# A change to a kernel

A Trainium2 kernel in Tile for eight cores. Each change is traced through the code before it is run; then its result is given, and at the end why.

## The inputs

From the reference program:

~~~python
D_MODEL = 1024
BATCH = 1
SEQ = 2048
DEPTH = 1
HEAD_DIM = 64
MIX_WIDTH = D_MODEL
FOURIER_WIDTH = MIX_WIDTH // 2
ATTN_WIDTH = MIX_WIDTH - FOURIER_WIDTH
N_FOURIER_GROUPS = FOURIER_WIDTH // HEAD_DIM
N_SLOTS = ATTN_WIDTH // HEAD_DIM
DILATED_CONFIGS = ((128, 1), (512, 4), (2048, 16))
N_CFG = len(DILATED_CONFIGS)
N_ATTN_HEADS = N_SLOTS * N_CFG
QKV_WIDTH = N_ATTN_HEADS * HEAD_DIM
IN_WIDTH = 2 * FOURIER_WIDTH + 3 * QKV_WIDTH + ATTN_WIDTH
SPLIT_POINTS = tuple(int(p) for p in np.cumsum([FOURIER_WIDTH, FOURIER_WIDTH, QKV_WIDTH, QKV_WIDTH, QKV_WIDTH]))
NORM_EPS = 1e-6
MASK_VALUE = -1e30
kernel_name = "hymba_fnet_longnet_encoder_block"
_drawn_inputs = setup_float32
def setup_float32(seed: int = 0) -> dict:
    key = jax.random.key(0)
    ks = jax.random.split(key, 7)
    x = jax.random.normal(ks[0], (BATCH, SEQ, D_MODEL), jnp.float32)
    norm_w = 1.0 + 0.02 * jax.random.normal(ks[1], (D_MODEL,), jnp.float32)
    w_in = jax.random.normal(ks[2], (D_MODEL, IN_WIDTH), jnp.float32) * D_MODEL ** -0.5
    q_norm_w = 1.0 + 0.02 * jax.random.normal(ks[3], (N_ATTN_HEADS, HEAD_DIM), jnp.float32)
    k_norm_w = 1.0 + 0.02 * jax.random.normal(ks[4], (N_ATTN_HEADS, HEAD_DIM), jnp.float32)
    w_fourier = jax.random.normal(ks[5], (N_FOURIER_GROUPS, HEAD_DIM, HEAD_DIM), jnp.float32) * HEAD_DIM ** -0.5
    w_out = jax.random.normal(ks[6], (MIX_WIDTH, D_MODEL), jnp.float32) * MIX_WIDTH ** -0.5
    return {"x": x, "norm_w": norm_w, "w_in": w_in, "q_norm_w": q_norm_w,
            "k_norm_w": k_norm_w, "w_fourier": w_fourier, "w_out": w_out}
def setup_float32(seed=0):
    import zlib
    import numpy as np
    out = dict(_drawn_inputs(seed))
    spreads = {}
    factors = {'norm_w': 5.991, 'q_norm_w': 8.0, 'k_norm_w': 8.0}
    for name, (base, spread) in spreads.items():
        noise = np.random.default_rng([zlib.crc32(name.encode()), seed]).standard_normal(out[name].shape)
        drawn = base * np.exp(spread * noise) if base else spread * noise
        out[name] = __import__('jax').numpy.asarray(drawn.astype(out[name].dtype))
    for name, factor in factors.items():
        out[name] = (out[name] * factor).astype(out[name].dtype)
    return out
def setup_inputs():
    return {k: jnp.asarray(v).astype(jnp.bfloat16) for k, v in setup_float32(0).items()}
~~~

## The kernel

This version passes the check below.

~~~python
import math
import ml_dtypes
import numpy as np
import concourse.bass as bass
from concourse import mybir
from concourse.libnrt import PhysicalAddress
from concourse.replica_groups import get_dma_mask_from_physical, logical_to_physical_core_id
BF = mybir.dt.bfloat16
FH = mybir.dt.float16
F32 = mybir.dt.float32
ACT = mybir.ActivationFunctionType
OP = mybir.AluOpType
GROUPS = [list(range(8))]
NEG = -1e30
def input_shard_spec():
    return {}
def _tables():
    p = np.arange(128)
    t = {}
    q = np.arange(128)[:, None]
    k = np.arange(256)[None, :] - 64
    rel = np.abs(k - q)
    bias = np.zeros((8, 128, 1664), np.float32)
    for s in range(8):
        for c, dil in enumerate((1, 4)):
            for v in range(3):
                b = np.where(rel <= 64, -(2.0 ** -(s + 1)) * dil * rel, NEG)
                if v == 1:
                    b[:, :64] = NEG
                if v == 2:
                    b[:, 192:] = NEG
                bias[s, :, c * 768 + v * 256:c * 768 + (v + 1) * 256] = b
        r3 = np.abs(q - np.arange(128)[None])
        bias[s, :, 1536:1664] = np.where(r3 <= 64, -(2.0 ** -(s + 1)) * 16 * r3, NEG)
    t["bias"] = bias
    cols = []
    at = {}
    def add(name, a):
        at[name] = (sum(c.shape[1] for c in cols), a.shape[1])
        cols.append(a.astype(np.float32))
    eye = np.eye(128)
    add("eye", eye)
    add("pair", ((p % 64)[:, None] == (p % 64)[None]) / 1024.0)
    add("ones", np.kron(np.eye(2), np.ones((64, 64))) / 64.0)
    add("f1m", (p // 16)[:, None] == np.arange(8)[None])
    add("f1r", (p % 16)[:, None] == np.arange(16)[None])
    add("f2m", (p // 4)[:, None] == np.arange(32)[None])
    add("f2r", (p % 4)[:, None] == np.arange(4)[None])
    add("b1m", (p % 8)[:, None] == np.arange(8)[None])
    add("b1r", (p // 8)[:, None] == np.arange(16)[None])
    add("b2m", (p % 32)[:, None] == np.arange(32)[None])
    add("b2r", (p // 32)[:, None] == np.arange(4)[None])
    kl, r = p // 16, p % 16
    k2, klc = p // 8, p % 8
    same = kl[:, None] == klc[None]
    ang = 2 * np.pi * r[:, None] * k2[None] / 16
    add("bc", np.cos(ang) * same)
    add("bs", np.sin(ang) * same)
    c64 = np.arange(64)
    a64 = 2 * np.pi * np.outer(c64, c64) / 64
    dd = np.zeros((128, 128))
    dd[:64, :64] = np.cos(a64)
    dd[:64, 64:] = -np.sin(a64)
    add("dd", dd)
    t["const"] = np.concatenate(cols, 1)
    t["at"] = at
    i = np.arange(128)
    ft = np.zeros((128, 16, 2, 128))
    for r_ in range(16):
        a = 2 * np.pi * ((16 * i + r_)[:, None] * i[None]) / 2048
        ft[:, r_, 0] = np.cos(a)
        ft[:, r_, 1] = np.sin(a)
    t["ft"] = ft
    return t
def kernel(tc, ins, outs):
    nc = tc.nc
    x = ins["x"][0]
    out = outs[0][0]
    w_in, w_out = ins["w_in"], ins["w_out"]
    T = _tables()
    bf = ml_dtypes.bfloat16
    d_bias = nc.inline_tensor(T["bias"].astype(bf), name="c_bias")
    d_const = nc.inline_tensor(T["const"].astype(bf), name="c_const")
    d_ft = nc.inline_tensor(T["ft"].astype(bf), name="c_ft")
    at = T["at"]
    ncst = T["const"].shape[1]
    d_turn = nc.dram_tensor("d_turn", [128, 16, 128], BF)
    d_v = nc.dram_tensor("d_v", [2560, 128], BF)
    with tc.sbuf_pool(name="sb", bufs=1) as sb, tc.sbuf_pool(name="wk", bufs=2) as wk, \
            tc.psum_pool(name="ps", bufs=3) as ps, tc.psum_pool(name="ps1", bufs=1) as ps1, \
            tc.psum_pool(name="ps2", bufs=2) as ps2:
        nc.scalar.add_instruction(mybir.InstLoadActFuncSet(
            name=nc.get_next_instruction_name(), engine=mybir.EngineType.Activation, act_func_set_id=6))
        x0 = sb.tile([128, 4, 1024], BF, name="x0", tag="P")
        cst = sb.tile([128, ncst], BF, name="cst")
        def load_x0(t, eng):
            eng.dma_start(out=x0[:, t, :], in_=x[t * 128:(t + 1) * 128, :])
        load_x0(0, nc.sync)
        load_x0(1, nc.scalar)
        nc.scalar.dma_start(out=cst[:, 0:256], in_=d_const[:, 0:256])
        pid = nc.sync.partition_id()
        def mm(*a, **k):
            tc.keep_in_program_order(nc.tensor.matmul(*a, **k))
        def keep(ins):
            tc.keep_in_program_order(ins)
        def tp(*a):
            tc.keep_in_program_order(nc.tensor.transpose(*a))
        xo = sb.tile([128, 4, 512], BF, name="xo")
        xv = x.rearrange("(j c i) (h f) -> c j h i f", j=4, c=8, h=2)
        def load_x(j):
            nc.sync.dma_start(out=xo[:, j, :], in_=xv[bass.ds(pid, 1), j].rearrange("a h i f -> (a h) i f"))
        load_x(1)
        load_x0(2, nc.sync)
        load_x0(3, nc.scalar)
        nwr = sb.tile([8, 128], BF, name="nwr")
        nc.scalar.dma_start(out=nwr[:], in_=ins["norm_w"].rearrange("(k p) -> k p", p=128))
        def C(name):
            a, n = at[name]
            return cst[:, a:a + n]
        eye = C("eye")
        def load_w(tile, slot, g):
            nc.sync.dma_start(
                out=tile[:, :, slot * 64:(slot + 1) * 64],
                in_=w_in.rearrange("(k p) f -> p k f", p=128)[:, :, bass.ds(pid * 64 + g * 512, 64)],
            )
        wt = {n: sb.tile([128, 8, 128], BF, name="w" + n) for n in "ABCG"}
        wv = sb.tile([128, 8, 256], BF, name="wv")
        bias = sb.tile([128, 1664], BF, name="bias")
        for i, g in enumerate((2, 3, 5, 6, 4, 7)):
            load_w(wt["ABC"[i // 2]], i % 2, g)
            if i == 1:
                nc.sync.dma_start(out=cst[:, 256:ncst], in_=d_const[:, 256:ncst])
            if i in (1, 3):
                load_x(2 + i // 2)
        hwr = sb.tile([1, 6, 64], BF, name="hwr")
        for i, n in enumerate(("q_norm_w", "k_norm_w")):
            nc.sync.dma_start(out=hwr[0:1, 3 * i:3 * i + 3, :], in_=ins[n].rearrange("(c s) d -> s c d", c=3)[bass.ds(pid, 1)])
        nc.sync.dma_start(out=bias[:], in_=d_bias[bass.ds(pid, 1), :, :].rearrange("a p f -> (a p) f"))
        def load_rest(after):
            load_x(0)
            for t in (wv[0:1, 0, 0:256:64], wt["G"][0:1, 0, 0:128:64], ft[0:1, 0, 0, 0:1], wfg[0:1, 0:1], zero[0:1, 0, 0:1]):
                nc.vector.tensor_copy(out=t, in_=after.to_broadcast([1, t.shape[1]]))
            for a in (0, 2304):
                nc.sync.dma_start(out=d_v[a:a + 256, :].rearrange("(a p) c -> p a c", p=128), in_=zero[:])
            for i, g in enumerate((8, 9, 10, 0)):
                load_w(wv, i, g)
            load_w(wt["G"], 0, 1)
            load_w(wt["G"], 1, 11)
            nc.sync.dma_start(out=ft[:], in_=d_ft[:, :, :, :])
            nc.sync.dma_start(out=wfg[:], in_=ins["w_fourier"][bass.ds(pid, 1), :, :].rearrange("a p f -> (a p) f"))
        wfg = sb.tile([64, 64], BF, name="wfg")
        zero = sb.tile([128, 2, 128], BF, name="zero")
        nc.gpsimd.memset(zero[:], 0.0)
        ft = sb.tile([128, 16, 2, 128], BF, name="ft", tag="t8")
        qk = sb.tile([128, 2048 + 2 * 2560 + 4096], FH, name="qk", tag="qk")
        q12 = qk[:, 0:2048]
        k1 = qk[:, 2048:4608]
        k2 = qk[:, 4608:7168]
        q3 = qk[:, 7168:9216]
        k3 = qk[:, 9216:11264]
        nc.vector.memset(qk[:, 2048:7168], 0.0)
        nc.vector.memset(k3[64:128, :], 0.0)
        V1 = sb.tile([128, 17, 128], BF, name="V1")
        V2 = sb.tile([128, 20, 128], BF, name="V2")
        VU = sb.tile([128, 16, 192], BF, name="VU")
        V3 = VU[:, :, 0:128]
        U = VU[:, :, 128:192]
        eps = sb.tile([128, 1], F32, name="eps")
        nc.vector.memset(eps[:], 1e-6)
        one = sb.tile([1, 1], BF, name="one")
        nc.vector.memset(one[:], 1.0)
        nw = sb.tile([128, 8], F32, name="nw")
        hn = sb.tile([128, 4, 8, 512], FH, name="hn", tag="t32")
        pair = sb.tile([128, 128], F32, name="pair")
        ss = sb.tile([128, 4], F32, name="ss")
        rs = sb.tile([128, 4], F32, name="rs")
        lnx = sb.tile([128, 4], F32, name="lnx")
        mine = sb.tile([128, 4, 8, 64], FH, name="mine", tag="t4a")
        nat = sb.tile([128, 8, 2048], FH, name="nat", tag="big")
        natv = nat[:].rearrange("p k (j c t) -> p j k c t", j=4, c=8)
        cc_hn = tc.collective(replica_groups=GROUPS, shared_outs=[hn[:, 1:4]], sems=4)
        cc = cc_hn.__enter__()
        def square(j):
            sq = wk.tile([128, 512], F32, name="xsq", tag="wa")
            keep(nc.vector.tensor_tensor_reduce(
                out=sq[:], in0=xo[:, j, :], in1=xo[:, j, :], scale=1.0, scalar=0.0, op0=OP.mult, op1=OP.add,
                accum_out=ss[:, j:j + 1]))
        def normalise(j, eng=None):
            pm = ps1.tile([128, 1], F32, name="pm", tag="misc")
            mm(pm[:], lhsT=pair[:], rhs=ss[:, j:j + 1], start=True, stop=True)
            keep(nc.scalar.activation(out=lnx[:, j:j + 1], in_=pm[:], func=ACT.Ln, bias=eps[:, 0:1]))
            keep(nc.scalar.activation(out=rs[:, j:j + 1], in_=lnx[:, j:j + 1], func=ACT.Exp, scale=-0.5))
            dj = wk.tile([128, 128], FH, name="dj")
            keep((eng or nc.vector).tensor_scalar(out=dj[:], in0=eye, scalar1=rs[:, j:j + 1], scalar2=None, op0=OP.mult))
            return dj
        def flip(j, dj):
            pt = (ps if j > 1 else ps1).tile([128, 4, 128], F32, name="pt", tag="mm" if j > 1 else "misc")
            for k in range(4):
                mm(pt[:, k, :], lhsT=xo[:, j, k * 128:(k + 1) * 128], rhs=dj[:], start=(k == 0), stop=(k == 3), skip_group_check=True)
            return pt
        def send(j, pt):
            keep(nc.vector.tensor_tensor(
                out=mine[:, j].rearrange("p (h k) t -> p k h t", h=2), in0=pt[:].rearrange("p k (h t) -> p k h t", h=2),
                in1=nw[:].rearrange("p (h k) -> p k h", h=2).unsqueeze(3).to_broadcast([128, 4, 2, 64]), op=OP.mult))
            inc = cc.remote_dma_broadcast_einops(
                hn[:, j], mine[:, j].rearrange("p k t -> p (k t)"), remote_sem=cc.sems[j], repeat="R p f -> S p R f")
            cc.wait_inc(cc.sems[j], inc, acquire=[hn[:, j]])
        sa = sb.tile([128, 4], F32, name="sa")
        sd = sb.tile([128, 4], F32, name="sd")
        s4 = sb.tile([128, 4], F32, name="s4")
        dg = sb.tile([128, 4, 128], FH, name="dg")
        pw = ps1.tile([128, 8], F32, name="pw", tag="misc")
        mm(pw[:], lhsT=nwr[:], rhs=eye[0:8, 0:8], start=True, stop=True)
        keep(nc.gpsimd.tensor_copy(out=pair[:], in_=C("pair")))
        p0 = [(ps, "mm"), (ps, "mm"), (ps, "mm"), (ps2, "S"), (ps2, "S"), (ps2, "O"), (ps2, "O")]
        p0 = [p.tile([128, 512], F32, name="p0", tag=t) for p, t in p0]
        def stand(k, t):
            mm(p0[k][:, t * 128:(t + 1) * 128], lhsT=x0[:, t, k * 128:(k + 1) * 128], rhs=dg[:, t, :],
               start=(t == 0), stop=(t == 3), skip_group_check=True)
        def lay(k):
            if k % 2:
                keep(nc.scalar.activation(out=nat[:, k, 0:512], in_=p0[k][:], func=ACT.Copy, scale=nw[:, k:k + 1]))
            else:
                keep(nc.vector.tensor_scalar(out=nat[:, k, 0:512], in0=p0[k][:], scalar1=nw[:, k:k + 1], scalar2=None, op0=OP.mult))
        for t in range(4):
            c = slice(t, t + 1)
            ja = wk.tile([128, 512], F32, name="ja", tag="wb")
            keep(nc.scalar.activation(out=ja[:], in_=x0[:, t, 0:512], func=ACT.Square, accum_out=sa[:, c]))
            jd = wk.tile([128, 512], F32, name="jd", tag="wa")
            keep(nc.vector.tensor_tensor_reduce(
                out=jd[:], in0=x0[:, t, 512:1024], in1=x0[:, t, 512:1024], scale=1.0, scalar=0.0, op0=OP.mult, op1=OP.add,
                accum_out=sd[:, c]))
            keep(nc.vector.tensor_tensor(out=s4[:, c], in0=sa[:, c], in1=sd[:, c], op=OP.add))
            keep(nc.scalar.activation(out=s4[:, c], in_=s4[:, c], func=ACT.Ln, scale=1.0 / 1024, bias=eps[:, 0:1]))
            keep(nc.scalar.activation(out=s4[:, c], in_=s4[:, c], func=ACT.Exp, scale=-0.5))
            keep((nc.vector if t == 3 else nc.gpsimd).tensor_scalar(out=dg[:, t, :], in0=eye, scalar1=s4[:, c], scalar2=None, op0=OP.mult))
            if t == 1:
                square(1)
                keep(nc.vector.tensor_copy(out=nw[:], in_=pw[:]))
            for k in range(7):
                stand(k, t)
            if t == 1:
                dj = normalise(1, nc.gpsimd)
            if t == 2:
                pt = flip(1, dj)
        lay(0)
        lay(1)
        p0.append(ps.tile([128, 512], F32, name="p0", tag="mm"))
        for t in range(4):
            stand(7, t)
        lay(2)
        lay(3)
        send(1, pt)
        for k in range(4, 8):
            lay(k)
        square(2)
        for v in (V1, V2, V3):
            keep(nc.gpsimd.memset(v[:, :, 0:64], 1.0))
        hw = sb.tile([128, 3], F32, name="hw")
        def head_weights():
            ph = ps1.tile([128, 3], F32, name="ph", tag="misc")
            for a in range(3):
                for h in range(2):
                    i = (0, 1, 3, 4, 2, 5)[2 * a + h]
                    mm(ph[h * 64:(h + 1) * 64, a:a + 1], lhsT=hwr[0:1, i, :], rhs=one[:], start=True, stop=True)
            nc.vector.tensor_copy(out=hw[:], in_=ph[:])
            nc.vector.tensor_scalar(out=hw[:, 0:1], in0=ph[:, 0:1], scalar1=0.125, scalar2=None, op0=OP.mult)
            nc.vector.tensor_scalar(out=hw[0:64, 2:3], in0=ph[0:64, 2:3], scalar1=0.125, scalar2=None, op0=OP.mult)
        def hview(j):
            return hn[:, j].rearrange("p c (k t) -> p c k t", k=8)
        def order(j):
            keep(nc.vector.tensor_copy(out=natv[:, j], in_=hview(j).rearrange("p c k t -> p k c t")))
        PP = sb.tile([128, 16, 640], BF, name="PP", tag="P")
        P1, P2, P3 = PP[:, :, 0:256], PP[:, :, 256:512], PP[:, :, 512:640]
        nm = sb.tile([128, 48], F32, name="nm")
        mb = sb.tile([128, 48], BF, name="mb")
        def soft(P, col, nk, bias_at, pS, idx):
            S = wk.tile([128, 256], F32, name="S", tag="S", bufs=4)
            i = nc.vector.tensor_tensor_reduce(
                out=S[:, 0:nk], in0=pS[:, 0:nk], in1=bias[:, bias_at:bias_at + nk], scale=-1.0, scalar=3e38,
                op0=OP.add, op1=OP.min, accum_out=nm[:, col:col + 1])
            if tight:
                keep(i)
            def expo():
                i = nc.scalar.activation(out=P[:, idx, :], in_=S[:, 0:nk], func=ACT.Exp, scale=-1.0, bias=nm[:, col:col + 1])
                if tight:
                    keep(i)
            expos.append(expo)
        tight = True
        expos = []
        def exps():
            while expos:
                expos.pop(0)()
        def att1(b):
            pS = ps2.tile([128, 256], F32, name="pS", tag="S")
            mm(pS[:], lhsT=q12[:, b * 128:(b + 1) * 128], rhs=k1[:, 192 + b * 128:448 + b * 128], start=True, stop=True)
            soft(P1, b, 256, {0: 256, 15: 512}.get(b, 0), pS, b)
        def att2(j, r4):
            pS = ps2.tile([128, 256], F32, name="pS", tag="S")
            q0 = j * 512 + r4
            mm(pS[:], lhsT=q12[:, q0:q0 + 509:4], rhs=k2[:, q0:q0 + 1021:4], start=True, stop=True)
            soft(P2, 16 + j * 4 + r4, 256, 768 + {0: 256, 3: 512}.get(j, 0), pS, j * 4 + r4)
        def att3(r):
            pS = ps2.tile([128, 256], F32, name="pS", tag="S")
            mm(pS[:, 0:128], lhsT=q3[:, r::16], rhs=k3[:, r::16], start=True, stop=True)
            soft(P3, 32 + r, 128, 1536, pS, r)
        def proj(wn, j, mid=None):
            pp = ps.tile([128, 512], F32, name="pp", tag="mm")
            for k in range(8):
                if mid:
                    mid(k)
                mm(pp[:], lhsT=wt[wn][:, k, :], rhs=hview(j)[:, :, k, :] if j else nat[:, k, 0:512], start=(k == 0), stop=(k == 7))
            return pp
        ones_b = C("ones")
        def finish(j, a, pp, sq, extra=()):
            pn = ps1.tile([128, 512], F32, name="pn", tag="misc")
            mm(pn[:], lhsT=ones_b, rhs=sq[:], start=True, stop=True)
            for f in extra:
                f()
            ln = wk.tile([128, 512], F32, name="ln", tag="wb")
            keep(nc.scalar.activation(out=ln[:], in_=pn[:], func=ACT.Ln, bias=eps[:, 0:1]))
            rr = wk.tile([128, 512], F32, name="rr", tag="wc")
            keep(nc.scalar.activation(out=rr[:], in_=ln[:], func=ACT.Exp, scale=-0.5))
            t0 = j * 512
            parts = [
                [(q12[:, t0:t0 + 512], 0, 128)],
                [(k1[0:64, 256 + t0:768 + t0], 0, 64), (k2[64:128, 256 + t0:768 + t0], 64, 128)],
                [(q3[:, t0:t0 + 512], 0, 128)],
            ][a]
            for dst, lo, hi in parts:
                keep(nc.vector.scalar_tensor_tensor(
                    out=dst, in0=pp[lo:hi, :], scalar=hw[lo:hi, a:a + 1], in1=rr[lo:hi, :], op0=OP.mult, op1=OP.mult))
            if a == 2:
                nc.sync.dma_start(out=k3[0:64, t0:t0 + 512], in_=q3[64:128, t0:t0 + 512])
        todo = []
        def score():
            if todo:
                f, *args = todo.pop(0)
                f(*args)
        prev = []
        def last(extra=()):
            while prev:
                finish(*prev.pop(0), extra)
        VS = sb.tile([128, 16, 128], BF, name="VS", tag="vs")
        pv = None
        def value(i, slots):
            nonlocal pv, tight
            if i % 2 == 0:
                pv = ps2.tile([128, 2, 256], F32, name="pv", tag="O")
            for k in range(8):
                if i == 0 and k == 6:
                    last()
                    tight = False
                if k in slots:
                    score()
                    exps()
                mm(pv[:, i % 2, :], lhsT=nat[:, k, i::16], rhs=wv[:, k, :], start=(k == 0), stop=(k == 7))
            if i % 2:
                nc.vector.tensor_copy(out=VU[:, i - 1:i + 1, 64:192], in_=pv[:, :, 128:256])
                nc.vector.tensor_copy(out=VS[:, i - 1:i + 1, :], in_=pv[:, :, 0:128])
            if i % 4 == 3:
                nc.sync.dma_start(out=d_v[256:2304, :].rearrange("(p r) c -> p r c", r=16)[:, i - 3:i + 1, :], in_=VS[:, i - 3:i + 1, :])
        own = []
        def mid(k):
            if k == 6:
                last((score,))
            if own and k == 1:
                own.append(normalise(own[0]))
            if own and k == 6:
                j = own[0]
                send(j, flip(j, own[1]))
                own.clear()
                if j < 3:
                    square(j + 1)
                else:
                    load_rest(mine[0:1, 3, 0, 0:1])
        for j in range(4):
            for a, wn in enumerate("ABC"):
                if j == 0 and a:
                    own.append(a + 1)
                pp = proj(wn, j, mid)
                sq = wk.tile([128, 512], BF, name="sq")
                keep(nc.scalar.activation(out=sq[:], in_=pp[:], func=ACT.Square))
                exps()
                prev.append((j, a, pp, sq))
                if j == 0:
                    if a == 0:
                        head_weights()
                elif a == 1:
                    order(j)
            if j == 0:
                cc_hn.__exit__(None, None, None)
            todo += [(att1, b) for b in range(4 * j - 1, 4 * j + 3) if b >= 0]
            if j:
                todo += [(att2, j - 1, r4) for r4 in range(4)]
        todo += [(att1, 15)] + [(att2, 3, r4) for r4 in range(4)] + [(att3, r) for r in range(16)]
        wo = sb.tile([128, 8, 1024], BF, name="wo", tag="t32")
        wov = w_out.rearrange("(s g d) f -> s d g f", s=2, d=64)
        for s in range(2):
            nc.sync.dma_start(out=wo[s * 64:(s + 1) * 64, :, :], in_=wov[s])
        for i in range(16):
            value(i, (2, 4, 6) if i % 2 else (4, 6))
        def load_v():
            nc.sync.dma_start(out=V1[:, :, 64:128], in_=d_v[192:2368, 0:64].rearrange("(b p) c -> p b c", p=128))
        def load_v2():
            for j in range(5):
                nc.sync.dma_start(out=V2[:, j * 4:j * 4 + 4, 64:128], in_=d_v[j * 512:j * 512 + 512, 64:128].rearrange("(p r) c -> p r c", r=4))
        sg = sb.tile([128, 4, 512], BF, name="sg")
        gh = sb.tile([128, 4, 512], BF, name="gh")
        def gate(j, mid=None):
            pp = ps.tile([128, 512], F32, name="pp", tag="mm")
            for k in range(8):
                if k == 5 and mid:
                    mid()
                mm(pp[:], lhsT=wt["G"][:, k, :], rhs=nat[:, k, j * 512:j * 512 + 512], start=(k == 0), stop=(k == 7))
            return pp
        def keep_gate(j, pp):
            nc.vector.tensor_copy(out=gh[:, j, :], in_=pp[:])
        def silu(j):
            e1 = wk.tile([128, 512], F32, name="e1", tag="wa")
            tc.keep_in_program_order(nc.scalar.activation(out=e1[:], in_=gh[:, j, :], func=ACT.Exp, scale=-1.0))
            e2 = wk.tile([128, 512], F32, name="e2", tag="wb")
            nc.scalar.activation(out=e2[:], in_=e1[:], func=ACT.Ln, bias=1.0)
            e3 = wk.tile([128, 512], BF, name="e3", tag="sq")
            nc.scalar.activation(out=e3[:], in_=e2[:], func=ACT.Exp, scale=-1.0)
            nc.gpsimd.tensor_tensor(out=sg[:, j, :], in0=gh[:, j, :], in1=e3[:], op=OP.mult)
        while todo:
            score()
            exps()
        nc.vector.tensor_scalar(out=mb[:, 0:32], in0=nm[:, 0:32], scalar1=-1.0, scalar2=None, op0=OP.mult)
        l1 = sb.tile([128, 16, 8], BF, name="l1")
        nc.vector.tensor_tensor(
            out=l1[:], in0=mb[:, 0:16].unsqueeze(2).to_broadcast([128, 16, 8]),
            in1=C("f1m").unsqueeze(1).to_broadcast([128, 16, 8]), op=OP.mult)
        l2 = sb.tile([128, 4, 4, 32], BF, name="l2")
        for r4 in range(4):
            nc.vector.tensor_tensor(
                out=l2[:, r4], in0=mb[:, 16 + r4:32:4].unsqueeze(2).to_broadcast([128, 4, 32]),
                in1=C("f2m").unsqueeze(1).to_broadcast([128, 4, 32]), op=OP.mult)
        G = sb.tile([128, 16, 128], BF, name="G", tag="t4b")
        def fourier1(g):
            pg = ps.tile([128, 4, 2, 64], F32, name="pg", tag="mm")
            for b in range(4):
                r = g * 4 + b
                for z in range(2):
                    mm(pg[:, b, z, :], lhsT=ft[:, r, z, :], rhs=U[:, r, :], start=True, stop=True)
            nc.scalar.copy(out=G[:, g * 4:(g + 1) * 4, :], in_=pg[:].rearrange("p b z c -> p b (z c)"))
            if g % 2:
                nc.sync.dma_start(out=d_turn[:, g * 4 - 4:g * 4 + 4, :], in_=G[:, g * 4 - 4:g * 4 + 4, :])
        for g in range(4):
            fourier1(g)
        load_v()
        def turn1():
            nonlocal pl
            pl = ps1.tile([128, 2, 16], F32, name="pl", tag="misc")
            mm(pl[:, 0, :], lhsT=l1[:].rearrange("p b i -> p (b i)"), rhs=C("f1r"), start=True, stop=False, skip_group_check=True)
            for r4 in range(4):
                mm(pl[:, 1, r4::4], lhsT=l2[:, r4].rearrange("p j i -> p (j i)"), rhs=C("f2r"), start=False, stop=(r4 == 3), skip_group_check=True)
        def turn2():
            nonlocal pb
            pb = ps1.tile([128, 2, 16], F32, name="pb", tag="misc")
            mm(pb[:, 0, :], lhsT=b1[:].rearrange("p i r -> p (i r)"), rhs=C("b1r"), start=True, stop=False, skip_group_check=True)
            for r4 in range(4):
                mm(pb[:, 1, r4::4], lhsT=b2[:, r4].rearrange("p i q -> p (i q)"), rhs=C("b2r"), start=False, stop=(r4 == 3), skip_group_check=True)
        pl = pb = None
        pp = gate(0, turn1)
        nc.vector.tensor_scalar(out=mb[:, 32:48], in0=nm[:, 32:48], scalar1=-1.0, scalar2=None, op0=OP.mult)
        mt = sb.tile([128, 16], F32, name="mt")
        nc.vector.tensor_tensor(out=mt[:], in0=pl[:, 0, :], in1=mb[:, 32:48], op=OP.max)
        M = sb.tile([128, 16], BF, name="M")
        nc.vector.tensor_tensor(out=M[:], in0=pl[:, 1, :], in1=mt[:], op=OP.max)
        b1 = sb.tile([128, 8, 16], BF, name="b1")
        nc.vector.tensor_tensor(
            out=b1[:], in0=M[:].unsqueeze(1).to_broadcast([128, 8, 16]),
            in1=C("b1m").unsqueeze(2).to_broadcast([128, 8, 16]), op=OP.mult)
        b2 = sb.tile([128, 4, 32, 4], BF, name="b2")
        for r4 in range(4):
            nc.vector.tensor_tensor(
                out=b2[:, r4], in0=M[:, r4::4].unsqueeze(1).to_broadcast([128, 32, 4]),
                in1=C("b2m").unsqueeze(2).to_broadcast([128, 32, 4]), op=OP.mult)
        keep_gate(0, pp)
        silu(0)
        pp = gate(1, turn2)
        dm = sb.tile([128, 48], F32, name="dm")
        nc.vector.scalar_tensor_tensor(
            out=dm[:, 0:32], in0=nm[:, 0:32], scalar=-1.0, in1=pb[:].rearrange("p a b -> p (a b)"), op0=OP.mult, op1=OP.subtract)
        nc.vector.scalar_tensor_tensor(
            out=dm[:, 32:48], in0=nm[:, 32:48], scalar=-1.0, in1=M[:], op0=OP.mult, op1=OP.subtract)
        wc = sb.tile([128, 48], F32, name="wc")
        nc.scalar.activation(out=wc[:], in_=dm[:], func=ACT.Exp)
        keep_gate(1, pp)
        pwm = ps1.tile([128, 64], F32, name="pwm", tag="misc")
        mm(pwm[:], lhsT=C("dd")[0:64, :], rhs=wfg[:], start=True, stop=True)
        wm = sb.tile([128, 64], BF, name="wm")
        nc.vector.tensor_scalar(out=wm[:], in0=pwm[:], scalar1=1.0 / math.sqrt(2048 * 64), scalar2=None, op0=OP.mult)
        GT = sb.tile([128, 16, 192], BF, name="GT", tag="t6")
        d_kl = d_turn.rearrange("(kh kl) r c -> (kl r) kh c", kl=8)
        for h in range(2):
            nc.sync.dma_start(out=GT[:, h * 8:h * 8 + 8, 64:192], in_=d_kl[:, h * 8:h * 8 + 8, :])
        load_v2()
        def scale(P, i, col, eng):
            w = wc[:, col:col + 1]
            if eng == "A":
                nc.scalar.activation(out=P[:, i, :], in_=P[:, i, :], func=ACT.Copy, scale=w)
            else:
                e = nc.vector if eng == "D" else nc.gpsimd
                e.tensor_scalar(out=P[:, i, :], in0=P[:, i, :], scalar1=w, scalar2=None, op0=OP.mult)
        for i in range(16):
            scale(P3, i, 32 + i, "DA"[i % 2])
        silu(1)
        pp = gate(2)
        keep_gate(2, pp)
        def scale_group(g):
            for i in range(g * 4, g * 4 + 4):
                scale(P1, i, i, "D")
                scale(P2, i, 16 + i, "GAGD"[i % 4])
        big = sb.tile([128, 16384], BF, name="bg", tag="big")
        PT = big[:, 0:8192].rearrange("p (b q) -> p b q", q=128)
        P1T = PT[:, 0:32].rearrange("p (b h) q -> p b h q", h=2)
        P2T = PT[:, 32:64].rearrange("p (b h) q -> p b h q", h=2)
        P3T = sb.tile([128, 16, 128], BF, name="P3T")
        n = nb = 0
        def evac(dst, src):
            nonlocal n
            n += 1
            if n % 4:
                nc.vector.tensor_copy(out=dst, in_=src)
            else:
                nc.scalar.copy(out=dst, in_=src)
        def bank(shape):
            nonlocal nb
            nb += 1
            return ps2.tile(shape, BF, name="pT", tag="S")
        def trans3(g):
            pt = bank([128, 8, 128])
            for b in range(8):
                tp(pt[:, b, :], P3[:, g * 8 + b, :], eye)
            evac(P3T[:, g * 8:(g + 1) * 8, :], pt[:])
        def trans(g):
            scale_group(g)
            for P, PTx in ((P1, P1T), (P2, P2T)):
                pt = bank([128, 4, 2, 128])
                for b in range(4):
                    for h in range(2):
                        tp(pt[:, b, h, :], P[:, g * 4 + b, h * 128:(h + 1) * 128], eye)
                evac(PTx[:, g * 4:(g + 1) * 4], pt[:])
        trans3(0)
        trans3(1)
        pp = gate(3)
        keep_gate(3, pp)
        nc.vector.tensor_scalar(out=GT[:, :, 0:64], in0=GT[:, :, 128:192], scalar1=-1.0, scalar2=None, op0=OP.mult)
        trans(0)
        silu(2)
        y = sb.tile([128, 4, 512], BF, name="y", tag="vs")
        yg = sb.tile([128, 4, 8, 64], BF, name="yg", tag="t8")
        fin = sb.tile([128, 4, 512], BF, name="fin", tag="t4a")
        allo = [sb.tile([128, 2, 8, 512], BF, name="allo", tag="qk"),
                big[:, 8192:16384].rearrange("p (a c f) -> p a c f", a=2, c=8)]
        outv = out.rearrange("(j c i) f -> j i c f", j=4, c=8)
        with tc.collective(replica_groups=GROUPS, shared_outs=[yg[:], allo[0][:], big[:, 8192:16384]], sems=8) as cc:
            def weigh(j, parts=1):
                po = ps2.tile([128, 512], F32, name="po", tag="O")
                ops = []
                for r in range(16):
                    ops.append((po[:, r::16], V3[:, r, :], P3T[:, r, j * 32:(j + 1) * 32]))
                for b in range(4):
                    for h in range(2):
                        ops.append((po[:, b * 128:(b + 1) * 128], V1[:, 4 * j + b + h, :], P1T[:, 4 * j + b, h, :]))
                for r4 in range(4):
                    for h in range(2):
                        ops.append((po[:, r4::4], V2[:, (j + h) * 4 + r4, :], P2T[:, 4 * j + r4, h, :]))
                for i, (o_, l_, r_) in enumerate(ops):
                    mm(o_, lhsT=l_, rhs=r_, start=(i == 0), stop=(i == len(ops) - 1), skip_group_check=True)
                ld = wk.tile([64, 512], F32, name="ld", tag="wb")
                rd = wk.tile([128, 512], F32, name="rd", tag="wc")
                ya = wk.tile([128, 512], BF, name="ya", tag="wa")
                for c in range(parts):
                    f = slice(c * 512 // parts, (c + 1) * 512 // parts)
                    nc.scalar.activation(out=ld[:, f], in_=po[0:64, f], func=ACT.Ln)
                    nc.scalar.activation(out=rd[64:128, f], in_=ld[:, f], func=ACT.Exp, scale=-1.0)
                    nc.vector.tensor_tensor(out=ya[64:128, f], in0=po[64:128, f], in1=rd[64:128, f], op=OP.mult)
                    nc.vector.tensor_tensor(out=y[64:128, j, f], in0=ya[64:128, f], in1=sg[64:128, j, f], op=OP.mult)
            def mix(j):
                pf = ps.tile([64, 512], F32, name="pf", tag="mm")
                mm(pf[:], lhsT=wm[:], rhs=PQ[:, j * 512:(j + 1) * 512], start=True, stop=True)
                nc.vector.tensor_tensor(out=y[0:64, j, :], in0=pf[:], in1=sg[0:64, j, :], op=OP.mult)
            def swap(j):
                inc = cc.remote_dma_broadcast_einops(
                    yg[:, j], y[:, j, :].rearrange("p (c t) -> p c t", c=8), remote_sem=cc.sems[j], rearrange="R p S f -> S p R f")
                cc.wait_inc(cc.sems[j], inc, acquire=[yg[:, j]])
            def project(j):
                pr = ps.tile([128, 512], F32, name="pr", tag="mm")
                for R in range(8):
                    for h in range(2):
                        mm(pr[h * 64:(h + 1) * 64, :], lhsT=yg[:, j, R, :], rhs=wo[:, R, h * 512:(h + 1) * 512],
                           start=(R == 0), stop=(R == 7), skip_group_check=True)
                nc.vector.tensor_tensor(out=fin[:, j, :], in0=pr[:], in1=xo[:, j, :], op=OP.add)
            PQ = sb.tile([128, 2048], BF, name="PQ", tag="t4b")
            for be in range(4):
                pq = ps.tile([128, 512], F32, name="pq", tag="mm")
                pqv = pq[:].rearrange("p (k2 h kl) -> p k2 h kl", k2=16, h=4)
                for h in range(4):
                    kh = 4 * be + h
                    for z, (lo, tab) in enumerate(((64, "bc"), (0, "bs"))):
                        mm(pqv[:, :, h, :], lhsT=GT[:, kh, lo:lo + 128], rhs=C(tab).rearrange("p (k2 kl) -> p k2 kl", k2=16),
                           start=(h == 0 and z == 0), stop=(h == 3 and z == 1), skip_group_check=True)
                (nc.scalar.copy if be % 2 else nc.vector.tensor_copy)(out=PQ[:].rearrange("p (k2 g f) -> p g k2 f", k2=16, g=4)[:, be], in_=pq[:].rearrange("p (k2 f) -> p k2 f", k2=16))
            weigh(0)
            silu(3)
            trans(1)
            mix(0)
            swap(0)
            weigh(1)
            trans(2)
            mix(1)
            swap(1)
            weigh(2)
            mix(2)
            swap(2)
            trans(3)
            weigh(3)
            mix(3)
            swap(3)
            for j in range(4):
                project(j)
            for arm in tc.SwitchCoreId([mybir.EngineType.Pool]):
                base = arm.logical - arm.logical % 8
                rank = arm.logical % 8
                phys = [logical_to_physical_core_id(base + r, arm.node_id_4) for r in range(8)]
                root = PhysicalAddress.from_phys(phys[0], node_id=arm.node_id_4)
                for j in range(4):
                    if rank:
                        cc.remote_dma(
                            allo[j // 2][:, j % 2, rank, :], fin[:, j, :], remote_sem=cc.sems[4 + j], pid=root.pnc, routing_id=root.rid,
                            dma_engine_mask=get_dma_mask_from_physical(phys[rank], phys[0]))
                    else:
                        n = sum(get_dma_mask_from_physical(p_, phys[0]).bit_count() for p_ in phys[1:])
                        cc.wait_inc(cc.sems[4 + j], n, acquire=[allo[j // 2][:, j % 2]])
        with tc.If(pid == 0):
            for j in range(4):
                for h in range(2):
                    nc.sync.dma_start(out=outv[j, :, 0, h * 512:(h + 1) * 512], in_=fin[h * 64:(h + 1) * 64, j, :])
                    nc.sync.dma_start(out=outv[j, :, 1:8, h * 512:(h + 1) * 512], in_=allo[j // 2][h * 64:(h + 1) * 64, j % 2, 1:8])
~~~

## The check

Each version is built for the chip and then run in the instruction-level simulator with its race detector on. The run must end, and the outputs must be finite and agree with the reference within bounds. A version can fail by a data race, a semaphore race, a deadlock, NaN or inf, wrong values, a read of memory that it has not written, or a refusal by the build. The simulator fills memory that was never written with NaN and refuses most reads of bytes that still belong to an earlier tile. Tile gives a tile its slot at its first write; tiles of one tag take their slots in the order in which the code first writes them, while other ready work may be reordered; a deadlock over slots is found when the kernel is built. The race detector takes semaphore waits and drains, with what follows from them, as order. Queue order serves between TensorE's matmuls and transposes, except in the row-tile case below; on another engine it does not order a compute instruction's write after an earlier compute instruction's read, whatever the distance. It also counts as data races, when nothing orders them, two engines on one PSUM bank and 32-partition quadrant, reads included; two matmuls from different row tiles of one tiling mode into one bank and quadrant; and two Pool instructions in which different Q7 cores both read or both write the same 16 partitions, the cores being counted from each operand's start partition. A wait on an engine's compute instruction covers its earlier compute instructions. Most reads of SBUF or PSUM bytes last written under another tensor's name are refused, padding included.

## Change 1, to the kernel above

~~~diff
--- before.py
+++ after.py
@@ -111,9 +111,9 @@
             nc.sync.dma_start(out=xo[:, j, :], in_=xv[bass.ds(pid, 1), j].rearrange("a h i f -> (a h) i f"))
         load_x(1)
         load_x0(2, nc.sync)
-        load_x0(3, nc.scalar)
         nwr = sb.tile([8, 128], BF, name="nwr")
         nc.scalar.dma_start(out=nwr[:], in_=ins["norm_w"].rearrange("(k p) -> k p", p=128))
+        load_x0(3, nc.scalar)
         def C(name):
             a, n = at[name]
             return cst[:, a:a + n]
@@ -158,8 +158,6 @@
         k2 = qk[:, 4608:7168]
         q3 = qk[:, 7168:9216]
         k3 = qk[:, 9216:11264]
-        nc.vector.memset(qk[:, 2048:7168], 0.0)
-        nc.vector.memset(k3[64:128, :], 0.0)
         V1 = sb.tile([128, 17, 128], BF, name="V1")
         V2 = sb.tile([128, 20, 128], BF, name="V2")
         VU = sb.tile([128, 16, 192], BF, name="VU")
@@ -186,7 +184,7 @@
                 out=sq[:], in0=xo[:, j, :], in1=xo[:, j, :], scale=1.0, scalar=0.0, op0=OP.mult, op1=OP.add,
                 accum_out=ss[:, j:j + 1]))
         def normalise(j, eng=None):
-            pm = ps1.tile([128, 1], F32, name="pm", tag="misc")
+            pm = (ps2 if j > 1 else ps1).tile([128, 1], F32, name="pm", tag="S" if j > 1 else "misc")
             mm(pm[:], lhsT=pair[:], rhs=ss[:, j:j + 1], start=True, stop=True)
             keep(nc.scalar.activation(out=lnx[:, j:j + 1], in_=pm[:], func=ACT.Ln, bias=eps[:, 0:1]))
             keep(nc.scalar.activation(out=rs[:, j:j + 1], in_=lnx[:, j:j + 1], func=ACT.Exp, scale=-0.5))
@@ -194,7 +192,7 @@
             keep((eng or nc.vector).tensor_scalar(out=dj[:], in0=eye, scalar1=rs[:, j:j + 1], scalar2=None, op0=OP.mult))
             return dj
         def flip(j, dj):
-            pt = (ps if j > 1 else ps1).tile([128, 4, 128], F32, name="pt", tag="mm" if j > 1 else "misc")
+            pt = (ps2 if j > 1 else ps1).tile([128, 4, 128], F32, name="pt", tag="O" if j > 1 else "misc")
             for k in range(4):
                 mm(pt[:, k, :], lhsT=xo[:, j, k * 128:(k + 1) * 128], rhs=dj[:], start=(k == 0), stop=(k == 3), skip_group_check=True)
             return pt
@@ -209,8 +207,6 @@
         sd = sb.tile([128, 4], F32, name="sd")
         s4 = sb.tile([128, 4], F32, name="s4")
         dg = sb.tile([128, 4, 128], FH, name="dg")
-        pw = ps1.tile([128, 8], F32, name="pw", tag="misc")
-        mm(pw[:], lhsT=nwr[:], rhs=eye[0:8, 0:8], start=True, stop=True)
         keep(nc.gpsimd.tensor_copy(out=pair[:], in_=C("pair")))
         p0 = [(ps, "mm"), (ps, "mm"), (ps, "mm"), (ps2, "S"), (ps2, "S"), (ps2, "O"), (ps2, "O")]
         p0 = [p.tile([128, 512], F32, name="p0", tag=t) for p, t in p0]
@@ -233,15 +229,17 @@
             keep(nc.vector.tensor_tensor(out=s4[:, c], in0=sa[:, c], in1=sd[:, c], op=OP.add))
             keep(nc.scalar.activation(out=s4[:, c], in_=s4[:, c], func=ACT.Ln, scale=1.0 / 1024, bias=eps[:, 0:1]))
             keep(nc.scalar.activation(out=s4[:, c], in_=s4[:, c], func=ACT.Exp, scale=-0.5))
-            keep((nc.vector if t == 3 else nc.gpsimd).tensor_scalar(out=dg[:, t, :], in0=eye, scalar1=s4[:, c], scalar2=None, op0=OP.mult))
-            if t == 1:
-                square(1)
-                keep(nc.vector.tensor_copy(out=nw[:], in_=pw[:]))
+            keep(nc.vector.tensor_scalar(out=dg[:, t, :], in0=eye, scalar1=s4[:, c], scalar2=None, op0=OP.mult))
             for k in range(7):
                 stand(k, t)
             if t == 1:
-                dj = normalise(1, nc.gpsimd)
+                square(1)
             if t == 2:
+                pw = ps1.tile([128, 8], F32, name="pw", tag="misc")
+                mm(pw[:], lhsT=nwr[:], rhs=eye[0:8, 0:8], start=True, stop=True)
+                keep(nc.vector.tensor_copy(out=nw[:], in_=pw[:]))
+                dj = normalise(1)
+            if t == 3:
                 pt = flip(1, dj)
         lay(0)
         lay(1)
@@ -254,6 +252,13 @@
         for k in range(4, 8):
             lay(k)
         square(2)
+        square(3)
+        keep(nc.gpsimd.memset(k1[64:128, :], 0.0))
+        keep(nc.gpsimd.memset(k2[0:64, :], 0.0))
+        for k, lo in ((k1, 0), (k2, 64)):
+            keep(nc.gpsimd.memset(k[lo:lo + 64, 0:256], 0.0))
+            keep(nc.gpsimd.memset(k[lo:lo + 64, 2304:2560], 0.0))
+        keep(nc.gpsimd.memset(k3[64:128, :], 0.0))
         for v in (V1, V2, V3):
             keep(nc.gpsimd.memset(v[:, :, 0:64], 1.0))
         hw = sb.tile([128, 3], F32, name="hw")
@@ -360,25 +365,21 @@
                 nc.vector.tensor_copy(out=VS[:, i - 1:i + 1, :], in_=pv[:, :, 0:128])
             if i % 4 == 3:
                 nc.sync.dma_start(out=d_v[256:2304, :].rearrange("(p r) c -> p r c", r=16)[:, i - 3:i + 1, :], in_=VS[:, i - 3:i + 1, :])
-        own = []
         def mid(k):
             if k == 6:
                 last((score,))
-            if own and k == 1:
-                own.append(normalise(own[0]))
-            if own and k == 6:
-                j = own[0]
-                send(j, flip(j, own[1]))
-                own.clear()
-                if j < 3:
-                    square(j + 1)
-                else:
-                    load_rest(mine[0:1, 3, 0, 0:1])
+        own = []
+        def rest(k):
+            mid(k)
+            if k == 0:
+                own[:] = [normalise(2), normalise(3)]
+            if k == 4:
+                for j in (2, 3):
+                    send(j, flip(j, own[j - 2]))
+                load_rest(mine[0:1, 3, 0, 0:1])
         for j in range(4):
             for a, wn in enumerate("ABC"):
-                if j == 0 and a:
-                    own.append(a + 1)
-                pp = proj(wn, j, mid)
+                pp = proj(wn, j, mid if j or a != 1 else rest)
                 sq = wk.tile([128, 512], BF, name="sq")
                 keep(nc.scalar.activation(out=sq[:], in_=pp[:], func=ACT.Square))
                 exps()
~~~

### Trace

1. The hunks, in order.
 - (a) `load_x0(3, nc.scalar)` moves behind the `nwr` load on the scalar queue.
 - (b) The two `nc.vector.memset` lines on `qk` go.
 - (c) `pm` takes `ps2` tag "S" for j>1.
 - (d) `pt` takes `ps2` tag "O" for j>1.
 - (e) The early `pw` matmul goes.
 - (f) `dg` is always on vector. `square(1)` follows the stands of t=1; `pw`, `nw` and `normalise(1)` sit at t=2; `flip(1)` sits at t=3.
 - (g) `square(3)` is added. Seven Pool memsets on `k1`, `k2`, `k3` stand before the Pool memsets of V1, V2, V3.
 - (h) `rest` replaces the `own` machinery: both normalises at k=0, both sends and `load_rest` at k=4 of `proj("B", 0)`.

2. Hunk (a). `nwr` is read by the `pw` matmul, now at t=2, and `x0[:, 3]` at t=3. Both reads are of tiles written by those DMAs, and Tile draws the semaphores. This closes.

3. Hunks (b) and (g), coverage. Are all padding bytes written before the score matmuls read them? `k1` has 2560 columns. Rows 64 to 127 are zeroed whole; rows 0 to 63 get columns 0..255 and 2304..2559. `finish` writes `k1[0:64, 256+t0:768+t0]` for t0 = 0, 512, 1024, 1536, so 256..2303. The union is complete. `k2` mirrors this, with rows 0 to 63 zero and rows 64 to 127 data. `k3[64:128]` is zeroed and the DMA fills `k3[0:64]`. `q12` and `q3` are written on all rows by `finish`. The first read, att1 b=0, takes k1 columns 192..447, all written by then. No unwritten byte is left, and all writes go under the one tile `qk`.

4. Hunk (e)/(f), tag "misc", one buffer. First writes run pw (t=2), pm1 (t=2), pt1 (t=3), ph, pn. `pw` is freed by the `nw` copy, `pm1` by the Ln, `pt1` by the multiply in `send(1, pt)`. `ph` comes after the whole of `proj("A", 0)`, later than that send. No cycle arises here. `nw` is first read by `lay(0)`, after t=3, so its move to t=2 is early enough.

5. Kept order across engines at t=2. Vector has dg[2], then the `nw` copy, then dj1. PE has stands of t=2 (needing dg[2]), the pw matmul, then the pm matmul (needing `ss[:, 1]` from `square(1)` at t=1). ACT has Ln and Exp for s4[2], then those for rs[1]. Every wait points backward. At t=3 the stands need dg[3], and `flip(1)` needs dj1. Then `lay(0)` frees p0[0], whose "mm" slot the eighth p0 can take.

6. Hunks (c), (d), (h), slots. "S" holds p0[3] and p0[4], freed by `lay(3)` and `lay(4)`; pm2 and pm3 take them and are freed by their Ln. "O" holds p0[5] and p0[6], freed by `lay(5)` and `lay(6)`; pt2 and pt3 take them, and both sends free them before `value(0)` writes `pv`. `dj` has two buffers: dj1 is released by `flip(1)`, so dj2 and dj3 both fit together at k=0. PE reaches the flips at k=4 after the pm matmuls of k=0. No deadlock shows.

7. `ss[:, 2]` and `ss[:, 3]` are written by the squares issued before `proj("A", 0)`. `square(3)` reads `xo[:, 3]`, loaded by `load_x(3)` at i=3 of the weight loop. The sends use separate `cc.sems[2]` and `cc.sems[3]`, each with its own `wait_inc`, both before `cc_hn.__exit__`. `load_rest` reads `mine[0:1, 3, 0, 0:1]` after send 3 has written it. No semaphore is shared by two streams, and `own` is filled at k=0 before k=4 indexes it.

8. Hunk (g), Pool neighbours. Which Q7 cores write which partitions? The check counts cores from the operand's start partition. `memset(k1[64:128, :], 0.0)` starts at 64, so cores 0..3 write 64..127. The earlier Pool `tensor_copy(out=pair[:], ...)` starts at 0, so cores 4..7 write 64..127. Likewise `memset(k[lo:lo + 64, 0:256], 0.0)` with lo=64, and `memset(k3[64:128, :], 0.0)`, are on cores 0..3, and directly behind `k3` comes `memset(v[:, :, 0:64], 1.0)` for V1, with cores 4..7 on 64..127.

9. Is there a wait between the k3 memset and the V1 memset? They are different tiles with no shared bytes, so no data dependency makes Tile draw one. `keep` gives only program order. The Trainium skill, "GPSIMD Engine Reference", states that consecutive Pool instructions are not a barrier between the cores, and that a core starts the next instruction when its own share is done. Core 4 can thus write V1 on partitions 64..79 while core 0 still writes k3 there. The check names two Pool instructions whose different cores both write the same 16 partitions as a data race, and its wording includes reads, so disjoint bytes do not excuse it.

10. Did the earlier code have such a pair? Its Pool outputs are `zero`, `pair`, `dg`, `dj`, the V tiles, `sg` in full height and `P2`, all starting at partition 0 as their inputs do, so core k always met its own 16 partitions. The start at 64 is new; the removed memsets of these areas ran on vector.

11. Weighing. Coverage, slots, kept order and semaphores close. The remaining fault is the k3 memset at start 64 beside the V1 memset at start 0, on the same partitions through different cores with no wait in the printed lines. What stays open is whether the builder adds an order of its own for such pairs. The forecast is a data race between Pool instructions, with moderate confidence.

Verdict before the run: it fails with a data race (chance of passing: 39 in 100).

### Result

The version passed the check.

## Why change 1 passed

A near version deadlocked:

~~~text
concourse.bass_interp.DeadlockException: Deadlock detected!
Tile wo_606 (needed by I-607, InstDMACopy from kernel.py::401) is waiting for a slot of tag 't32' of pool 'sb' (bufs=1); all of that tag's slots are held by hn_155.
Tile pw_250 (needed by I-251, InstMatmult from kernel.py::103) is waiting for a slot of tag 'misc' of pool 'ps1' (bufs=1); all of that tag's slots are held by pt_245.
If the tiles on a line above must be live at the same time, raise bufs= for their tag or give some of them another tag.
Core 0, ins I-252, InstTensorCopy from kernel.py::243 deadlocked waiting for instruction I-251, InstMatmult from kernel.py::103 to complete in instruction I-252
[cut]
~~~

From that version to this one:

~~~diff
--- before.py
+++ after.py
@@ -112,7 +112,7 @@
         load_x(1)
         load_x0(2, nc.sync)
-        load_x0(3, nc.scalar)
         nwr = sb.tile([8, 128], BF, name="nwr")
         nc.scalar.dma_start(out=nwr[:], in_=ins["norm_w"].rearrange("(k p) -> k p", p=128))
+        load_x0(3, nc.scalar)
         def C(name):
             a, n = at[name]
@@ -236,10 +236,10 @@
                 square(1)
             if t == 2:
+                pw = ps1.tile([128, 8], F32, name="pw", tag="misc")
+                mm(pw[:], lhsT=nwr[:], rhs=eye[0:8, 0:8], start=True, stop=True)
+                keep(nc.vector.tensor_copy(out=nw[:], in_=pw[:]))
                 dj = normalise(1)
             if t == 3:
                 pt = flip(1, dj)
-        pw = ps1.tile([128, 8], F32, name="pw", tag="misc")
-        mm(pw[:], lhsT=nwr[:], rhs=eye[0:8, 0:8], start=True, stop=True)
-        keep(nc.vector.tensor_copy(out=nw[:], in_=pw[:]))
         lay(0)
         lay(1)
~~~

The place most likely to break is the one-buffer tag `misc` of `ps1`. In this version its first writes run `pw`, then `pm` of `normalise(1)`, both at t=2, then `pt` of `flip(1, dj)` at t=3. Each is released before the next needs the slot: `pw` by `keep(nc.vector.tensor_copy(out=nw[:], in_=pw[:]))`, `pm` by its Ln. `pt` is read by `send(1, pt)`, which multiplies by `nw`, and `nw` is already filled.

The near version wrote `pw` after the loop, behind `flip(1, dj)`. Its message shows it: `pw_250` waits for `misc`, held by `pt_245`. That slot is freed only by the `send` multiply, which needs `nw`, which is copied from `pw`. The cycle is closed, and `I-252`, the copy, waits on matmul `I-251`. The `wo_606` line is likely a consequence, since `hn` is held while the sends cannot finish. Moving the three `pw` lines to t=2 removes it. The rule comes from the message: a tile waits while all slots of its tag are held.

The new Pool memsets at start 64 raised no race, but neither the printed lines nor the pass identifies which order protected them.

The trace in hindsight. Steps 9 and 11 went wrong. Step 9 turned "`memset(k3[64:128, :], 0.0)`" beside the V1 memset into the finding, having assumed that no shared bytes and program order mean no wait. The printed lines do not establish that: whether an order is placed between such Pool instructions is not shown, and the step took its absence as proof. Step 11 named that open point and still forecast a data race. The core counting of step 8 is right, and the hazard without a wait is real on trn2. Step 10 is right: the earlier Pool operands that it lists all start at partition 0.

The deciding place was reached: step 4 lists pw, pm1, pt1 and their releases correctly, and says `nw` is early enough for `lay(0)`. It did not say that `send(1, pt)` needs `nw` too, which is what makes the order decisive. Step 6's slot count stands.

To carry over. When a one-buffer PSUM tag's tiles are reordered, check that nothing the release of each tile needs comes from a tile first written later under that tag. A suspected Pool race across start partitions needs a shown lack of order, not just disjoint bytes.
